# Two-layer network of gated feed-forwards and delta, RWKV and retention mixers

A Trainium2 kernel in Tile, and a series of changes to it. Each change is traced through the code, then its result is given.

The kernel runs two layers over 528 tokens, held feature-major in two halves of 272 and 256 columns. In each projection unit except `ba`, `load_w` brings in a weight block by DMA, `split` cuts it into a float32r high part and remainder, and `mm3` accumulates three products per block in a PSUM bank that the scalar and vector engines then read. The delta and RWKV mixers work on supers of up to two chunks of at most 64 rows as generators that take turns; they build triangular matrices, invert them through `inverse_base` and `inverse_levels`, and run the recurrences. Tiles come from rings with fixed slot counts such as `p2`, `i2` and `ws`, and large activations rotate through ten `mid` slots. Tile derives every semaphore from the traced reads and writes, and it grants slots in first-write order within a tag.

## The inputs

The reference program's inputs, by name, type and shape:

~~~text
x: float32 [1, 512, 1024]
meta_tokens: float32 [16, 1024]
ln_g: float32 [2, 3, 1024]
ln_b: float32 [2, 3, 1024]
w_ff1_in: float32 [2, 1024, 5632]
w_ff1_out: float32 [2, 2816, 1024]
w_ff2_in: float32 [2, 1024, 5632]
w_ff2_out: float32 [2, 2816, 1024]
w_in: float32 [2, 1024, 3720]
w_out: float32 [2, 1024, 1024]
gdn_conv_w: float32 [2, 4, 1536]
gdn_a_log: float32 [2, 4]
gdn_dt_bias: float32 [2, 4]
gdn_norm_w: float32 [2, 128]
rwkv_mu: float32 [2, 896]
rwkv_w0: float32 [2, 256]
rwkv_w_up: float32 [2, 32, 256]
rwkv_a0: float32 [2, 256]
rwkv_a_up: float32 [2, 32, 256]
rwkv_g_up: float32 [2, 64, 256]
rwkv_k_k: float32 [2, 256]
rwkv_k_a: float32 [2, 256]
rwkv_r_k: float32 [2, 4, 64]
rwkv_lnx_g: float32 [2, 256]
rwkv_lnx_b: float32 [2, 256]
ret_norm_g: float32 [2, 256]
ret_norm_b: float32 [2, 256]
~~~

## The kernel

This version passes the check below. Parts that the changes do not touch are left out, as marked.

~~~python
import math
from contextlib import ExitStack
import numpy as np
import concourse.bass as bass
import concourse.tile as tile
from concourse import mybir
from concourse._compat import with_exitstack
F32 = mybir.dt.float32
F32R = mybir.dt.float32r
I32 = mybir.dt.int32
AF = mybir.ActivationFunctionType
ALU = mybir.AluOpType
PSUM = bass.MemoryType.PSUM
DRAM = bass.MemoryType.DRAM
L = 2
T = 528
NMAX = 272
NH = (272, 256)
T0 = (0, 272)
NF = 22
GROUPS = ((0, 8), (8, 8), (16, 6))
ALPHA = (2.0 * L) ** 0.25
LN_EPS = 1e-5
RSQRT = (-0.49999807, 0.375001003, -0.314047223, 0.273950612)
SUPERS = (
# ... lines 26 to 28 left out
LEVELS = (16, 32)
DECAY = -0.5 * math.exp(-0.5)
_C = {}
_n = 0
for _name, _w in (("id", 128), ("u2", 128), ("mneg", 128), ("lvl", 2 * 64), ("rm", 128), ("rm0", 32),
                  ("u", 128), ("rot", 128), ("b2", 128), ("hm", 4), ("bm", 2), ("g128", 4), ("g16", 4)):
    _C[_name] = (_n, _n + _w)
    _n += _w
NCST = _n
_P = {}
_n = 0
for _name, _w in (("lng", 24), ("lnb", 24), ("conv", 48), ("mu", 7), ("a0", 2), ("kk", 2), ("ka", 2), ("rk", 2),
                  ("lxg", 2), ("lxb", 2), ("rg", 2), ("rb", 2), ("nw", 1), ("dt", 4), ("al", 4)):
    _P[_name] = (_n, _n + _w)
    _n += _w
NPAR = _n
def bc(ap, axis, shape):
    return ap.unsqueeze(axis).to_broadcast(list(shape))
@with_exitstack
def body(ctx, tc, xT, w1i, w1o, w2i, w2o, win, wba, wout, par, wsm, wupx, cst, tab, out):
    nc = tc.nc
    V, A, G, PE = nc.vector, nc.scalar, nc.gpsimd, nc.tensor
    cp = ctx.enter_context(tc.tile_pool(name="const", bufs=1))
    pp = ctx.enter_context(tc.tile_pool(name="params", bufs=1))
    mid = ctx.enter_context(tc.tile_pool(name="mid", bufs=10))
    wr = ctx.enter_context(tc.tile_pool(name="wraw", bufs=3))
    wh = ctx.enter_context(tc.tile_pool(name="whl", bufs=3))
    wk = ctx.enter_context(tc.tile_pool(name="work", bufs=1))
    st = ctx.enter_context(tc.tile_pool(name="state", bufs=1))
    psA = ctx.enter_context(tc.tile_pool(name="psA", bufs=2, space=PSUM))
    psL = ctx.enter_context(tc.tile_pool(name="psL", bufs=1, space=PSUM))
    psB = ctx.enter_context(tc.tile_pool(name="psB", bufs=2, space=PSUM))
    psC = ctx.enter_context(tc.tile_pool(name="psC", bufs=3, space=PSUM))
    dr = ctx.enter_context(tc.tile_pool(name="dram", bufs=1, space=DRAM))
    RINGS = {
        "ws": (276, 5), "acc": (NMAX, 2), "dg": (NMAX, 2),
        "p2": (2 * NMAX, 15), "p1": (264, 8), "i2": (512, 5), "xr": (256, 2), "i1": (256, 2), "c2": (512, 2), "c1": (256, 2),
        "ti": (4, 16), "tp": (4, 18), "s6": (24, 2), "tf": (24, 10),
    }
    def ring(tag, *shape, name="t"):
        return wk.tile([128, *shape], F32, tag=tag, name=name, bufs=RINGS[tag][1])
    def TI(n, name="ti"):
        return ring("ti", n, name=name)
    def TP(n, name="tp"):
        return ring("tp", n, name=name)
    def TF(n, name="tf"):
        return ring("tf", n, name=name)
    def M8(dt=F32, name="m8"):
        return mid.tile([128, 8, NMAX], dt, tag="mid", name=name)
    def bank(pool, name="ps"):
        return pool.tile([128, 512], F32, tag="bank", name=name)
    C = cp.tile([128, NCST], F32, name="cst")
    def consts():
        nc.sync.dma_start(out=C, in_=cst)
        for l in range(L):
            S["par", l] = pp.tile([128, NPAR], F32, name=f"par{l}")
            nc.sync.dma_start(out=S["par", l], in_=par[l])
    cs = {k: C[:, a:b] for k, (a, b) in _C.items()}
    lvl = cs["lvl"].rearrange("p (l i) -> p l i", l=2)
    ones = cp.tile([128, 128], F32, name="ones")
    def tt(e, o, a, b, op):
        e.tensor_tensor(out=o, in0=a, in1=b, op=op)
    def stt(o, a, s, b, op0, op1):
        V.scalar_tensor_tensor(out=o, in0=a, scalar=s, in1=b, op0=op0, op1=op1)
    def ts(e, o, a, s1, op0, s2=None, op1=None):
        if s2 is None:
            e.tensor_scalar(out=o, in0=a, scalar1=s1, scalar2=None, op0=op0)
        else:
            e.tensor_scalar(out=o, in0=a, scalar1=s1, scalar2=s2, op0=op0, op1=op1)
    def act(o, a, f, **kw):
        A.activation(out=o, in_=a, func=f, **kw)
    def mm(o, l, r, start=True, stop=True):
        PE.matmul(o, lhsT=l, rhs=r, start=start, stop=stop)
    def rsqrt(v, n, rows=128, new=TI):
        t, y, p = (new(n, x)[:rows] for x in ("rt", "ry", "rp"))
        ts(V, y.bitcast(I32), v.bitcast(I32), -0.5, ALU.mult, float(0x5F3759DF), ALU.add)
        tt(V, t, y, y, ALU.mult)
        tt(V, t, t, v, ALU.mult)
        ts(V, p, t, -1.0, ALU.add, RSQRT[3], ALU.mult)
        ts(V, t, t, -1.0, ALU.add)
        for c in RSQRT[2::-1]:
            stt(p, p, c, t, ALU.add, ALU.mult)
        stt(y, p, 1.0, y, ALU.add, ALU.mult)
        return y
    def split(hi, lo, x, e=V):
        act(hi, x, AF.Copy)
        tt(e, lo, x, hi.bitcast(F32), ALU.subtract)
    def load_w(src, nk):
        raw = wr.tile([128, 1024], F32, tag="raw", name="raw")
        nc.sync.dma_start(out=raw[:, : nk * 128], in_=src)
        w = wh.tile([128, 2, 8, 128], F32R, tag="whl", name="whl")
        r3 = raw.rearrange("p (k c) -> p k c", k=8)
        for a in range(0, nk, 4):
            b = min(nk, a + 4)
            split(w[:, 0, a:b], w[:, 1, a:b], r3[:, a:b])
        return w
    def mm3(ps, w, x, nk, m=128, first=0):
        n = ps.shape[-1]
        i = 0
        for k in (*range(first, nk), *range(first)):
            for a, b in ((0, 0), (0, 1), (1, 0)):
                PE.matmul(ps, lhsT=w[:, a, k, :m], rhs=x[b][:, k, :n], start=(i == 0), stop=(i == 3 * nk - 1))
                i += 1
    S = {}
    nh, off = list(NH), [0, 0]
    def hv_(hf):
        return S["h", hf][:, :, : nh[hf]]
    def new_hl(hf):
        S["hl", hf] = (M8(F32R, "hi"), M8(F32R, "lo"))
        return S["hl", hf]
    def add_r(hf, m):
        hv = hv_(hf)
        if m == 0:
            S["acc", hf] = ring("acc", nh[hf], name="acc")
        elif m == 1:
            tt(G, S["acc", hf], hv[:, 0], hv[:, 1], ALU.add)
        else:
            tt(G, S["acc", hf], S["acc", hf], hv[:, m], ALU.add)
    def layer_norm(hf, l, j, last=False):
        n, t0 = nh[hf], T0[hf] + off[hf]
        hv = hv_(hf)
        end = last and hf == 1
        if not last:
            hl = new_hl(hf)
            for t in hl:
                G.memset(t[:, 0, 0:1].bitcast(F32), 0.0)
        pm = bank(psL, "pmean")
        mm(pm[:, :n], ones, S["acc", hf], True, not end)
        if end:
            mm(pm[:, :n], ones, hv[:, 7], False, True)
        w = n // 4
        pv = bank(psL, "pvar")
        sqs = []
        for k in range(0, 8, 2):
            stt(hv[:, k: k + 2], bc(pm[:, :n], 1, (128, 2, n)), -1.0 / 1024, hv[:, k: k + 2], ALU.mult, ALU.add)
            sq = ring("p2", 2, n, name="sq")
            act(sq, hv[:, k: k + 2], AF.Square)
            sqs.append(sq)
            if k == 2:
                tt(V if end else G, sqs[0], sqs[0], sq, ALU.add)
            if k == 6:
                tt(V, sqs[2], sqs[2], sq, ALU.add)
                tt(V, sqs[0], sqs[0], sqs[2], ALU.add)
        sq = sqs[0]
        tt(V, sq[:, 0], sq[:, 0], sq[:, 1], ALU.add)
        for i in range(4):
            mm(pv[:w, i: i + 1], sq[:, 0, i * w: i * w + w], ones[:, 0:1])
        v = TF(4, "var")[:w]
        ts(V, v, pv[:w, :4], 1.0 / 1024, ALU.mult, LN_EPS / ALPHA ** 2, ALU.add)
        rs = rsqrt(v, 4, w, new=TF)
        pb = bank(psL, "prs")
        d = ring("dg", 4, w, name="diag")[:w]
        tt(V, d, bc(cs["id"][:w, :w], 1, (w, 4, w)), bc(rs, 2, (w, 4, w)), ALU.mult)
        mm(pb[:, :n], ones[:w], d.rearrange("p c t -> p (c t)"))
        g0, b0 = _P["lng"][0] + 8 * j, _P["lnb"][0] + 8 * j
        P = S["par", l]
        def g(i):
            return P[:, g0 + i: g0 + i + 1]
        def b(i):
            return P[:, b0 + i: b0 + i + 1]
        for k in range(0, 8, 2):
            kk = slice(k, k + 2)
            if last:
                tt(V, hv[:, kk], hv[:, kk], bc(pb[:, :n], 1, (128, 2, n)), ALU.mult)
                act(hv[:, k], hv[:, k], AF.Identity, scale=g(k), bias=b(k))
                if end:
                    ts(G, hv[:, k + 1], hv[:, k + 1], g(k + 1), ALU.mult, b(k + 1), ALU.add)
                else:
                    act(hv[:, k + 1], hv[:, k + 1], AF.Identity, scale=g(k + 1), bias=b(k + 1))
                nc.sync.dma_start(out=out[:, kk, t0 - 16: t0 + n - 16], in_=hv[:, kk])
                continue
            for i in (k, k + 1):
                hi, lo = hl[0][:, i, :n], hl[1][:, i, :n]
                stt(hv[:, i], hv[:, i], g(i), pb[:, :n], ALU.mult, ALU.mult)
                act(hi, hv[:, i], AF.Identity, bias=b(i))
                stt(lo, hv[:, i], b(i), hi.bitcast(F32), ALU.add, ALU.subtract)
                act(hv[:, i], hv[:, i], AF.Identity, bias=b(i))
    def ff_units(l, wi, wo, j, last=False):
        units = []
        def gate(f, fi):
            def run(hf, w):
                n = nh[hf]
                ps = bank(psA, "gate")[:, :n]
                mm3(ps, w, S["hl", hf], 8)
                t = ring("ws", n, name="tanh")
                act(t, ps, AF.Tanh, scale=0.5)
                m = ring("ws", n, name="m")
                stt(m, t, 1.0, ps, ALU.add, ALU.mult)
                S["m", hf] = m
            return (wi[l, 2 * f], 8, run)
        def up(f, fi):
            def run(hf, w):
                n = nh[hf]
                if fi == 0:
                    S["g", hf] = (M8(F32R, "ghi"), M8(F32R, "glo"))
                g = S["g", hf]
                ps = bank(psA, "up")[:, :n]
                mm3(ps, w, S["hl", hf], 8)
                m = S["m", hf]
                tt(V, m, m, ps, ALU.mult)
                split(g[0][:, fi, :n], g[1][:, fi, :n], m)
            return (wi[l, 2 * f + 1], 8, run)
        def outu(k0, gk, m, lastg):
            def run(hf, w):
                n = nh[hf]
                ps = bank(psA, "ffo")[:, :n]
                mm3(ps, w, S["g", hf], gk)
                hv = hv_(hf)[:, m]
                stt(hv, ps, 0.25 / ALPHA, hv, ALU.mult, ALU.add)
                if lastg and not (last and hf == 1 and m == 7):
                    add_r(hf, m)
            o = (k0 * 8 + m * gk) * 128 * 128
            return (wo[l, o: o + gk * 128 * 128].rearrange("(p c) -> p c", p=128), gk, run)
# ... lines 242 to 251 left out
        def split_x(hf, w):
            n, o = nh[hf], off[hf]
            unspill(hf)
            hl, hv = new_hl(hf), hv_(hf)
            for k in range(0, 8, 2):
                split(hl[0][:, k: k + 2, :n], hl[1][:, k: k + 2, :n], hv[:, k: k + 2])
            S["yl", hf] = (M8(F32R, "yhi"), M8(F32R, "ylo"))
            yl, y = S["yl", hf], S["rt", hf]
            S.pop(("vz", hf))
            for k in (6, 4):
                split(yl[0][:, k: k + 2, :n], yl[1][:, k: k + 2, :n], y[:, k: k + 2, o: o + n])
        def zy(i):
            def run(hf, w):
                n, o = nh[hf], off[hf]
                yl, y = S["yl", hf], S["rt", hf][:, i, o: o + n]
                ps = bank(psA, "z")[:, :n]
                mm3(ps, w, S["hl", hf], 8)
                z = ring("ws", n, name="zt")
                silu2(z, ps, n)
                stt(y, z, S["par2"][:, 7:8], y, ALU.mult, ALU.mult)
                split(yl[0][:, i, :n], yl[1][:, i, :n], y)
            return (win[l, 25 + i], 8, run)
        def split_y(hf, w):
            n, o = nh[hf], off[hf]
            w = slice(o, o + n)
            S["yl", hf] = hl = (M8(F32R, "yhi"), M8(F32R, "ylo"))
            y, vz = S.pop(("rt", hf)), S.pop(("vz", hf))
            for k in (6, 4, 0, 2):
                if k < 4:
                    tt(V, y[:, k: k + 2, w], y[:, k: k + 2, w], vz[:, k + 4: k + 6, w], ALU.mult)
                split(hl[0][:, k: k + 2, :n], hl[1][:, k: k + 2, :n], y[:, k: k + 2, w])
            unspill(hf)
# ... lines 284 to 289 left out
            def run(hf, w, m=m):
                n = nh[hf]
                ps = bank(psA, "out")[:, :n]
                if m == 0:
                    S.pop(("rt", hf), None)
                mm3(ps, w, S["yl", hf], 8, first=4)
                hv = hv_(hf)[:, m]
                stt(hv, ps, 1.0 / ALPHA, hv, ALU.mult, ALU.add)
                add_r(hf, m)
# ... lines 299 to 301 left out
    def run_half(units, hf):
        for src, nk, fn in units:
            fn(hf, load_w(src, nk) if src is not None else None)
    def silu2(dst, x, n, src=None):
        t = ring("ws", n, name="tanh")
        act(t, x, AF.Tanh, scale=0.5)
        stt(dst, t, 1.0, x, ALU.add, ALU.mult)
    def in_units(l):
        P = S["par"]
        units = []
        def keep(hf, name):
            if (name, hf) not in S:
                S[name, hf] = M8(name=name)
            return S[name, hf]
        halo = wk.tile([128, 19, 3], F32, tag="halo", name="halo", bufs=2)
        def ba():
            def run(hf, w):
                n = nh[hf]
                ps = bank(psA, "ba")[:16, :n]
                w, hl = S["wba"], S["hl", hf]
                for a in range(2):
                    for k in range(8):
                        PE.matmul(ps, lhsT=w[:, k], rhs=hl[a][:, k, :n], start=a + k == 0, stop=a + k == 8)
                t = ring("ws", n, name="baT")
                act(t[:16], ps, AF.Copy)
                gdn_gates(hf, t)
            return (None, 0, run)
        def conv(i):
            def run(hf, w):
                n = nh[hf]
                ps = bank(psA, "qkv")[:, :n]
                mm3(ps, w, S["hl", hf], 8)
                p = ring("ws", n + 3, name="pc")
                act(p[:, 3:], ps, AF.Copy)
                if hf == 0:
                    G.memset(p[:, 0:3], 0.0)
                    G.tensor_copy(halo[:, i], p[:, n: n + 3])
                else:
                    G.tensor_copy(p[:, 0:3], halo[:, i])
                c = ring("ws", n, name="conv")
                c0 = _P["conv"][0] + 4 * i
                act(c, ps, AF.Identity, scale=P[:, c0 + 3: c0 + 4])
                for tap in (0, 1, 2):
                    stt(c, p[:, tap: tap + n], P[:, c0 + tap: c0 + tap + 1], c, ALU.mult, ALU.add)
                if i < 4:
                    d = keep(hf, "qk")[:, 2 * i + 1, :n]
                elif i < 8:
                    d = keep(hf, "qk")[:, 2 * (i - 4), :n]
                else:
                    d = keep(hf, "vz")[:, i - 8, :n]
                silu2(d, c, n)
            return (win[l, i], 8, run)
        def rw(i):
            def run(hf, w):
                n = nh[hf]
                if i == 4:
                    for si in range(len(SUPERS[hf])):
                        ret_all(hf, si)
                ps = bank(psA, "rw")[:, :n]
                mm3(ps, w, S["hl", hf], 8)
                p = ring("ws", n + 1, name="pr")
                act(p[:, 1:], ps, AF.Copy)
                if hf == 0:
                    G.memset(p[:, 0:1], 0.0)
                    G.tensor_copy(halo[:, 12 + i, 0:1], p[:, n: n + 1])
                else:
                    G.tensor_copy(p[:, 0:1], halo[:, 12 + i, 0:1])
                d = keep(hf, "rk")[:, i, :n]
                mu = P[:, _P["mu"][0] + i: _P["mu"][0] + i + 1]
                if i in (4, 5):
                    c = ring("ws", n, name="vmix")
                    act(c, ps, AF.Identity, scale=S["par2"][:, i: i + 1])
                    for s, _, nch, Cn, _ in SUPERS[hf]:
                        for q in range(nch):
                            a, b = s + q * Cn, s + (nch - 1 - q) * Cn
                            stt(d[:, b: b + Cn], p[:, a: a + Cn], mu, c[:, a: a + Cn], ALU.mult, ALU.add)
                else:
                    act(d, ps, AF.Identity, scale=S["par2"][:, i: i + 1])
                    stt(d, p[:, 0:n], mu, d, ALU.mult, ALU.add)
            return (win[l, 12 + i], 8, run)
        def rt(i):
            def run(hf, w):
                n = nh[hf]
                ps = bank(psA, "rt")[:, :n]
                mm3(ps, w, S["hl", hf], 8)
                d = keep(hf, "rt")[:, i, :n]
                if i < 2:
                    q = ring("ws", n, name="rq")
                    act(q, ps, AF.Copy)
                    pr = bank(psA, "rot")[:, :n]
                    mm(pr, cs["rot"], q)
                    tb = [ring("ws", n, name="tab") for _ in range(2)]
                    for j in range(2):
                        nc.sync.dma_start(out=tb[j], in_=tab[hf, :, 2 * i + j, :n])
                    tt(V, d, pr, tb[1], ALU.mult)
                    tt(G, q, q, tb[0], ALU.mult)
                    tt(G, d, d, q, ALU.add)
                elif i < 4:
                    act(d, ps, AF.Copy)
                else:
                    silu2(d, ps, n)
            return (win[l, 19 + i], 8, run)
        def zz(i):
            def run(hf, w):
                n = nh[hf]
                ps = bank(psA, "z")[:, :n]
                mm3(ps, w, S["hl", hf], 8)
                z = ring("ws", n, name="zt")
                silu2(z, ps, n)
                act(keep(hf, "vz")[:, 4 + i, :n], z, AF.Copy, scale=S["par2"][:, 7:8])
            return (win[l, 25 + i], 8, run)
        cv = [conv(i) for i in (4, 5, 6, 7, 0, 1, 2, 3, 8, 9, 10, 11)]
        turn = [f for i in range(7) for f in (cv[i], rw(i))]
        return [rt(i) for i in range(6)] + [ba()] + turn + cv[7:], [zz(i) for i in range(4)]
    def inverse_base(dg, dw, nch, Cn):
        BS = 16
# ... lines 418 to 420 left out
        HS = nb * blk
        parts = nch * 8 * nb
        Mg, Am = dg["M"], dw["Am"]
        def M(c, h):
            r = slice(64 * c, 64 * c + Cn)
            return Mg[r, h, 64 * c: 64 * c + Cn] if h < 4 else Am[h % 2][r, 2 * c + (h - 4) // 2, :Cn]
        def at(t, off, ap):
            return bass.AP(tensor=t.tensor, offset=t.offset + off, ap=ap)
# ... lines 429 to 431 left out
        for c in range(nch):
            r = slice(64 * c, 64 * c + Cn)
            o = c * 8 * HS
            nc.sync.dma_start(out=at(md, o, [[Cn, Cn], [HS, 4], [1, Cn]]), in_=Mg[r, :, 64 * c: 64 * c + Cn])
            for e in range(2):
                nc.sync.dma_start(out=at(md, o + (4 + e) * HS, [[Cn, Cn], [2 * HS, 2], [1, Cn]]),
                                  in_=Am[e][r, 2 * c: 2 * c + 2, :Cn])
        B = ring("i1", BS, BS, name="B")[:parts]
        nc.sync.dma_start(out=B, in_=at(md, 0, [[blk, parts], [Cn, BS], [1, BS]]))
        XB = ring("i2", 2, BS, BS, name="XB")[:parts]
        X0 = XB[:, 0]
        G.memset(X0, 0.0)
        G.memset(X0.rearrange("p j i -> p (j i)")[:, 0: BS * BS: BS + 1], 1.0)
        tmp = ring("i1", BS, BS, name="tmp")[:parts]
        for k in range(BS - 1, 0, -1):
            sh = (parts, k, BS - k)
            tt(V, tmp[:, :k, k:], bc(B[:, :k, k], 2, sh), bc(X0[:, k, k:], 1, sh), ALU.mult)
            tt(V, X0[:, :k, k:], X0[:, :k, k:], tmp[:, :k, k:], ALU.subtract)
        if nb == 1:
            X = ring("i2", 8, Cn, name="x0")
            xo = S["xd0", S["ix"]]
            nc.sync.dma_start(out=xo, in_=X0)
            nc.sync.dma_start(out=X[:n], in_=at(xo, 0, [[BS, BS], [BS * BS, 8], [1, BS]]))
            return M, X, None
        V.tensor_copy(XB[:, 1], X0.rearrange("p j i -> p i j"))
        for x in range(2):
            nc.sync.dma_start(out=at(xd, x * 16 * HS, [[blk, parts], [Cn, BS], [1, BS]]), in_=XB[:, x])
        X, Y = ring("i2", 8, 64, name="X"), ring("i2", 8, 64, name="Y")
        for x, t in ((1, Y), (0, X)):
            for c in range(nch):
                nc.sync.dma_start(out=t[64 * c: 64 * c + 64], in_=at(xd, (x * 16 + c * 8) * HS, [[Cn, Cn], [HS, 8], [1, Cn]]))
        return M, X, Y
    def inverse_levels(out, M, X, Y, nch):
        if Y is None:
            out["X"] = X[:, 0:4], X[:, 4:8]
            return
        lo, up = slice(0, 64), slice(64, 128)
        for li in (0, 1):
            mask = bc(lvl[:, li], 1, (128, 8, 64))
            def prod(f, name, cs_=range(nch), hs=range(8)):
                p = bank(psB, name).rearrange("p (h i) -> p h i", h=8)
                for h in hs:
                    for c in cs_:
                        r = slice(64 * c, 64 * c + 64)
                        l_, r_ = f(r, c, h)
                        mm(p[r, h], l_, r_)
                return p
            pz = prod(lambda r, c, h: (M(c, h), Y[r, h]), "pz")
            Zt = ring("i2", 8, 64, name="Zt")
            tt(V, Zt, pz, mask, ALU.mult)
            yield
            px = prod(lambda r, c, h: (Zt[r, h], X[r, h]), "px")
            if li == 0:
                X2 = ring("i2", 8, 64, name="X")
                tt(V, X2, X, px, ALU.subtract)
                yield
                py = prod(lambda r, c, h: (X[r, h], Zt[r, h]), "py")
                Y2 = ring("i2", 8, 64, name="Y")
                tt(V, Y2, Y, py, ALU.subtract)
                X, Y = X2, Y2
                yield
        Xg, Xr = out["g"]["M"], ring("xr", 4, 64, name="Xr")
        for r in (up, lo):
            tt(V, Xg[r, :, r], X[r, 0:4], px[r, 0:4], ALU.subtract)
        tt(V, Xr, X[:, 4:8], px[:, 4:8], ALU.subtract)
        py = prod(lambda r, c, h: (X[r, h], Zt[r, h]), "py", (0,), range(4))
        Y2 = Z2 = ring("i1", 4, 64, name="YZ")
        tt(V, Y2[lo], Y[lo, 0:4], py[lo, 0:4], ALU.subtract)
        yield
        pz = bank(psB, "pz2").rearrange("p (h i) -> p h i", h=8)
        for h in range(4):
            mm(pz[up, h], Xg[lo, h, up], Y2[lo, h])
        act(Z2[up], pz[up, 0:4], AF.Copy)
        yield
        px = bank(psB, "px2").rearrange("p (h i) -> p h i", h=8)
        for h in range(4):
            mm(px[lo, h], Z2[up, h], Xg[up, h, up])
        act(Xg[lo, :, up], px[lo, 0:4], AF.Copy, scale=-1.0)
        yield
        out["X"] = Xg, Xr
    def gdn_gates(hf, baT):
        P = S["par"]
        sup = SUPERS[hf]
        ns = len(sup)
        N4 = ns * 4
        bat = TF(ns * 8, "bat")
        b3 = bat.rearrange("p (s j) -> p s j", s=ns)
        G.memset(bat, 0.0)
        pt = bank(psB, "pba")
        for i, (s, n, _, _, _) in enumerate(sup):
            PE.transpose(pt[:n, 16 * i: 16 * i + 16], baT[:16, s: s + n], cs["id"][:16, :16])
            V.tensor_copy(b3[:n, i], pt[:n, 16 * i: 16 * i + 8])
            tt(V, b3[:n, i], b3[:n, i], pt[:n, 16 * i + 8: 16 * i + 16], ALU.add)
        def v4(t):
            return t.rearrange("p (s j) -> p s j", s=ns)
        beta = wk.tile([128, 16], F32, tag="beta", name="beta", bufs=2)[:, :N4]
        act(v4(beta), b3[:, :, 0:4], AF.Exp, scale=-1.0)
        ts(V, beta, beta, 1.0, ALU.add)
        V.reciprocal(out=beta, in_=beta)
        ax, e, s_, s2, p = (TF(N4, "sp") for _ in range(5))
        dt = P[:, _P["dt"][0]: _P["dt"][1]]
        tt(V, v4(ax), b3[:, :, 4:8], bc(dt, 1, (128, ns, 4)), ALU.add)
        act(e, ax, AF.Abs)
        act(e, e, AF.Exp, scale=-1.0)
        ts(V, s_, e, 2.0, ALU.add)
        V.reciprocal(out=s_, in_=s_)
        tt(V, s_, s_, e, ALU.mult)
        tt(V, s2, s_, s_, ALU.mult)
        ts(V, p, s2, 1.0 / 13, ALU.mult)
        for d in (11, 9, 7, 5, 3):
            stt(p, p, 1.0 / d, s2, ALU.add, ALU.mult)
        stt(p, p, 1.0, s_, ALU.add, ALU.mult)
        ts(V, ax, ax, 0.0, ALU.max)
        stt(ax, p, 2.0, ax, ALU.mult, ALU.add)
        g = TF(N4, "g")
        tt(V, v4(g), v4(ax), bc(S["nega"], 1, (128, ns, 4)), ALU.mult)
        pg = bank(psB, "pg")
        mm(pg[:, :N4], cs["u"], g)
        Gt = wk.tile([128, 32], F32, tag="G", name="G", bufs=2)
        V.tensor_copy(Gt[:, :N4], pg[:, :N4])
        V.tensor_copy(Gt[:, 16: 16 + N4], g)
        S["beta", hf] = v4(beta)
        S["G", hf] = v4(Gt[:, :N4])
        S["g_", hf] = v4(Gt[:, 16: 16 + N4])
    def gdn_pre(hf, si, d, pool):
        s, n, nch, Cn, _ = SUPERS[hf][si]
        qk = S["qk", hf].rearrange("p (h j) t -> p h j t", j=2)
        g, Gt, beta = S["g_", hf][:n, si], S["G", hf][:, si], S["beta", hf][:n, si]
        def f4(ap, w):
            return ap.rearrange("p (h i) -> p h i", h=4)
        gU = ring("p2", 4, n, name="gU")
        tt(G, gU[:n], bc(cs["u"][:n, :n], 1, (n, 4, n)), bc(g, 2, (n, 4, n)), ALU.mult)
        pG = bank(pool, "pG")[:, : 4 * n].rearrange("p (h i) -> p h i", h=4)
        mm(pG, ones[:n], gU[:n])
        eG = ring("p2", 4, n, name="eG")
        act(eG, pG, AF.Exp)
        dec, kf = gU, TP(4, "kf")
        tt(V, dec[:n], pG[:n], bc(Gt[:n], 2, (n, 4, n)), ALU.subtract)
        tt(V, kf[:n], pG[:n, :, n - 1], Gt[:n], ALU.subtract)
        act(kf[:n], kf[:n], AF.Exp)
        tt(G, dec[:n], dec[:n], bc(cs["mneg"][:n, :n], 1, (n, 4, n)), ALU.add)
        act(dec[:n], dec[:n], AF.Exp)
        gl = wk.tile([128, 4], F32, tag="gl", name="gl", bufs=2)
# ... lines 575 to 577 left out
        pq = bank(pool, "pq").rearrange("p (h d) -> p h d", h=4)
        kd = ring("p2", 4, 128, name="kd")
        for h in range(4):
            PE.transpose(pq[:n, h], qk[:, h, 1, s: s + n], cs["id"])
        for h in range(4):
            act(kd[:n, h], pq[:n, h], AF.Square, accum_out=nq[:n, h: h + 1])
        yield
        pk = bank(pool, "pk").rearrange("p (h d) -> p h d", h=4)
        for h in range(4):
            PE.transpose(pk[:n, h], qk[:, h, 0, s: s + n], cs["id"])
        for h in range(4):
            act(kd[:n, h], pk[:n, h], AF.Square, accum_out=nk[:n, h: h + 1])
# ... lines 590 to 597 left out
        tt(V, kd[:n], pk[:n], bc(kf[:n], 2, (n, 4, 128)), ALU.mult)
        pv = bank(pool, "pv").rearrange("p (h d) -> p h d", h=4)
        for h in range(4):
            PE.transpose(pv[:n, h], S["vz", hf][:, h, s: s + n], cs["id"])
# ... lines 602 to 619 left out
    def gdn_chain(hf, si, d):
# ... lines 621 to 624 left out
        R = d["vs"]
# ... lines 626 to 652 left out
    def gdn_post(hf, si, d):
# ... lines 654 to 665 left out
        yield
    def head_norm(py, n, eps, small="ti", big="c1"):
        st6 = ring("s6", 24, name="st6")
        s6 = st6.rearrange("p (h j) -> p h j", h=4)
# ... lines 670 to 684 left out
    def rwkv_pre(hf, si, d, pool):
# ... lines 686 to 688 left out
        sl = slice(s, s + n)
        r_, k_, v_ = t[:, 0:2, sl], t[:, 2:4, sl], t[:, 4:6, sl]
        x1 = t[:, 6, sl]
        def pc(ap):
            return ap.rearrange("p j (c t) -> p j c t", c=nch)
        def two(name, wide=n):
            return ring("p1", 2, wide, name=name)
        xw = ring("p1", n, name="xw")
        act(xw[:32], x1[:32], AF.Tanh)
        G.memset(xw[32:33], 1.0)
        pw = bank(pool, "pw")
        mm(pw[:n, :256], xw[:33], S["wupx"])
        tw = ring("p1", 256, name="tw")
        act(tw[:n], pw[:n, :256], AF.Tanh, scale=0.5)
        ts(V, tw[:n], tw[:n], 1.0, ALU.add)
        yield
        pL = bank(pool, "pL")[:, : 2 * n].rearrange("p (j t) -> p j t", j=2)
        for j in range(2):
            mm(pL[:, j], tw[:n, 128 * j: 128 * j + 128], cs["u2"][:n, :n])
        Pt = ring("p1", 2, nch, Cn + 1, name="Pt")
        G.memset(Pt[:, :, :, 0:1], 1.0)
        act(Pt[:, :, :, 1:], pc(pL), AF.Exp, scale=DECAY)
# ... lines 711 to 713 left out
        pa = bank(pool, "pa")[:, : 2 * n].rearrange("p (j t) -> p j t", j=2)
        ta, kap, m = two("ta"), two("kap"), two("m")
        for j in range(2):
            mm(pa[:, j], S["wsm"][32:64, 128 * j: 128 * j + 128], x1[32:64])
        for j in range(2):
            act(ta[:, j], pa[:, j], AF.Tanh, scale=0.5, bias=P2[:, 8 + j: 9 + j])
            act(kap[:, j], k_[:, j], AF.Copy, scale=P[:, _P["kk"][0] + j: _P["kk"][0] + j + 1])
            act(m[:, j], ta[:, j], AF.Identity, scale=P2[:, 10 + j: 11 + j], bias=P2[:, 12 + j: 13 + j])
        kp = m
        tt(V, kp, m, k_, ALU.mult)
        sq = two("sqk")
        act(sq, kap, AF.Square)
        yield
        pn = bank(pool, "pn")[:, : 2 * n].rearrange("p (j t) -> p j t", j=2)
        mm(pn, cs["b2"], sq)
        rec = sq
        ts(V, rec, pn, 2.0, ALU.mult, 2e-6, ALU.add)
        V.reciprocal(out=rec, in_=rec)
        bb = ta
        stt(bb, ta, 1.0, kap, ALU.add, ALU.mult)
        tt(V, bb, bb, rec, ALU.mult)
        yield
        bk = ring("p2", 2, 2 * nch, w, name="bk")
        if w > Cn:
            G.memset(bk, 0.0)
        bi = slice(0, 4, 3) if nch == 2 else slice(0, 1)
        ki = slice(1, 3) if nch == 2 else slice(1, 2)
        tt(G, bk[:, :, bi, :Cn], pc(bb), pc(iP), ALU.mult)
        tt(G, bk[:, :, ki, :Cn], pc(kp), pc(iP), ALU.mult)
        kr = ring("p2", 2, nch, 2, Cn, name="kr")
        tt(G, kr[:, :, :, 0], pc(kap), Pt[:, :, :, 0:Cn], ALU.mult)
        tt(G, kr[:, :, :, 1], pc(r_), Pt[:, :, :, 1:], ALU.mult)
        pcm = wk.tile([128, 2, 2, 2], F32, tag="pcm", name="pcm", bufs=2)
        for c in range(nch):
            tt(G, pcm[:, c], bc(cs["bm"], 1, (128, 2, 2)), Pt[:, :, c, Cn:].to_broadcast([128, 2, 2]), ALU.mult)
        yield
        rkp = kap
        tt(G, rkp, r_, kp, ALU.mult)
        pb = bank(pool, "pb")[:, : 2 * n].rearrange("p (j t) -> p j t", j=2)
        for j in range(2):
            mm(pb[:, j], S["rk2"][:, j], rkp[:, j])
        bv = two("bv")
        for c in range(nch):
            cc, cv = slice(c * Cn, c * Cn + Cn), slice((nch - 1 - c) * Cn, (nch - c) * Cn)
            tt(V, bv[:, :, cc], pb[:, :, cc], v_[:, :, cv], ALU.mult)
        yield
        Am = []
        w2 = 2 * w
        rmask = cs["rm"] if nch == 2 else cs["rm0"]
        bkc = bk.rearrange("p j (c b) t -> p j c (b t)", c=nch)
        pA = [bank(pool, "pAr")[:w2, : nch * 4 * Cn].rearrange("p (q i) -> p q i", q=2 * nch) for _ in range(2)]
# ... lines 765 to 769 left out
        for e in range(2):
            a = ring("p2", 2 * nch, 2 * Cn, name="Am")
            tt(V, a[:w2], pA[e], bc(rmask[:w2, : 2 * Cn], 1, (w2, 2 * nch, 2 * Cn)), ALU.mult)
            Am.append(a)
        yield
        UV = ring("p2", nch, 256, name="UV")
# ... lines 776 to 778 left out
        for j in range(2):
            if nch == 2:
                PE.transpose(pvt[:n, 128 * j: 128 * j + 128], v_[:, j], cs["id"])
            else:
                mm(pvt[w: w + Cn, 128 * j: 128 * j + 128], v_[:, j], cs["id"])
        for c in range(nch):
            r = slice(w, w + Cn) if c == 0 else slice(0, Cn)
            act(UV[r, c], pvt[r, :256], AF.Copy)
        pbk = bank(pool, "pbk").rearrange("p (q d) -> p q d", q=4)
        for c in range(nch):
            for j in range(2):
                PE.transpose(pbk[:w2, 2 * c + j], bkc[:, j, c], cs["id"])
        bkt = t[:, 0:4, sl] if n == 128 else ring("p2", 2 * nch, 128, name="bkt")
        act(bkt[:w2], pbk[:w2, : 2 * nch], AF.Copy)
        d.update(Am=Am, UV=UV, bkt=bkt, kr=kr, pcm=pcm, bv=bv)
        yield
    def rwkv_chain(hf, si, d):
        s, n, nch, Cn, w = SUPERS[hf][si]
        w2 = 2 * w
        Am, UV, kr, bkt = d["Am"], d["UV"], d["kr"], d["bkt"]
        yv = ring("c1", 4, 64, name="yv")
        d["yv"] = yv
        for c in range(nch):
# ... lines 802 to 812 left out
            R = ring("c1", 256, name="R")
# ... lines 814 to 906 left out
    def load_params(l):
        P = S["par"] = S["par", l]
        S["wsm"] = pp.tile([128, 256], F32, name="wsm")
        nc.sync.dma_start(out=S["wsm"], in_=wsm[l])
        S["wupx"] = pp.tile([33, 256], F32, name="wupx")
# ... lines 912 to 914 left out
        w = pp.tile([128, 8, 16], F32R, name="wba")
        split(w[:, :, 0:8], w[:, :, 8:16], raw)
        S["wba"] = w
        Q = pp.tile([128, 22], F32, name=f"par2{l}")
        def col(name, i=0, n=None):
            a, b = _P[name]
            return P[:, a + i: (b if n is None else a + i + n)]
# ... lines 922 to 927 left out
        na = pp.tile([128, 4], F32, name="nega")
# ... lines 929 to 931 left out
        rk2 = pp.tile([128, 2, 128], F32, name="rk2")
# ... lines 933 to 935 left out
    def scratch():
        HS64 = 64 * 64 + 64
        zero = M8(name="zero").rearrange("p k t -> p (k t)")[:, :520]
        G.memset(zero, 0.0)
        for i in range(2):
            S["md", i] = dr.tile([16, HS64], F32, name=f"md{i}")
            S["xd", i] = dr.tile([128, 1040], F32, name=f"xd{i}")
            S["md0", i] = dr.tile([8, 256], F32, name=f"md0{i}")
            S["xd0", i] = dr.tile([8, 256], F32, name=f"xd0{i}")
            S["hd", i] = dr.tile([128, 8, NH[i]], F32, name=f"hd{i}")
            for j in range(2):
                nc.sync.dma_start(out=S["xd", i][:, 520 * j: 520 * j + 520], in_=zero)
    def load_x(hf):
        S["h", hf] = M8(name="h")
        hl = new_hl(hf)
        for k in range(0, 8, 2):
            nc.sync.dma_start(out=hv_(hf)[:, k: k + 2], in_=xT[:, k: k + 2, T0[hf]: T0[hf] + nh[hf]])
            split(hl[0][:, k: k + 2, : nh[hf]], hl[1][:, k: k + 2, : nh[hf]], hv_(hf)[:, k: k + 2])
    def spill(hf):
        nc.sync.dma_start(out=S["hd", hf][:, :, off[hf]:], in_=hv_(hf))
    def unspill(hf):
        S["h", hf] = M8(name="h")
        nc.sync.dma_start(out=hv_(hf), in_=S["hd", hf][:, :, off[hf]:])
    def turns(*gens):
        gens = list(gens)
        while gens:
            for g in list(gens):
                try:
                    next(g)
                except StopIteration:
                    gens.remove(g)
            yield
    def drain(g):
        for _ in g:
            pass
    def mixer(hf):
        ns = len(SUPERS[hf])
        D = [{} for _ in range(ns)]
        def pre(si, pool=psB):
            g, r = D[si].setdefault("g", {}), D[si].setdefault("r", {})
            yield from turns(gdn_pre(hf, si, g, pool), rwkv_pre(hf, si, r, pool))
        def base(si):
            _, _, nch, Cn, _ = SUPERS[hf][si]
            D[si]["inv"] = inverse_base(D[si]["g"], D[si]["r"], nch, Cn)
            yield
        def levels(si):
            d = D[si]
            yield from inverse_levels(d, *d.pop("inv"), SUPERS[hf][si][2])
            d["g"]["X"], d["r"]["X"] = d["X"]
        def chain(si):
            yield from turns(gdn_chain(hf, si, D[si]["g"]), rwkv_chain(hf, si, D[si]["r"]))
        def post(si):
            yield from turns(gdn_post(hf, si, D[si]["g"]), rwkv_post(hf, si, D[si]["r"]))
        def seq(*gens):
            for g in gens:
                yield from g
# ... lines 992 to 1003 left out
        for k in ("qk", "rk"):
            S.pop((k, hf))
    def go(seq):
        for x in seq:
            if callable(x):
                x()
            else:
                run_half([x[0]], x[1])
    def of(units, hf):
        return [(x, hf) for x in units]
    def mix(a, b):
        o, i, j = [], 0, 0
        while i < len(a) or j < len(b):
            if j == len(b) or (i < len(a) and i * len(b) <= j * len(a)):
                o.append(a[i])
                i += 1
            else:
                o.append(b[j])
                j += 1
        return o
    def warm_up():
        G.memset(ones, 1.0)
        p = bank(psL, "warm")
        for i in range(12):
            mm(p[:, :128], ones, ones)
    for l in range(L):
        u = ff_units(l, w1i, w1o, 0)
# ... lines 1031 to 1036 left out
            u[0][2](0, w0)
            run_half(u[1:s1], 0)
            consts()
            scratch()
        load_params(l)
        S["Sg"] = st.tile([128, 4, 128], F32, name="Sg")
        S["Sr"] = st.tile([128, 2, 128], F32, name="Sr")
        S["St"] = st.tile([128, 4, 64], F32, name="St")
        ui, uz = in_units(l)
        late = ((False, True), (True, False))[l]
        ua, ub = (ui if c else ui + uz for c in late)
        if l == 0:
            h = 13
            s2 = 42
            run_half(u[s1:s2], 0)
            load_x(1)
            run_half(u[s2:], 0)
            spill(0)
            go(of(u[:h], 1))
            spill(1)
            go(of(ua, 0))
            unspill(1)
            mixer(0)
            go(of(u[h:-9], 1))
        else:
# ... lines 1062 to 1084 left out
        unspill(0)
        if not last:
            sf = 66
            go(of(v[n:], 0)[:sf - 69])
            go(of(uob[:1], 1) + of(v[sf:], 0) + of(uob[1:], 1))
        else:
            ah, c2 = 46, 56
            go(of(v[n:ah], 0) + of(uob, 1) + of(v[ah:c2], 0) + of(v[:c2], 1) + of(v[c2:], 0) + of(v[c2:], 1))
def _consts():
    c = np.zeros((128, NCST), np.float32)
    def put(name, a):
        lo, hi = _C[name]
        c[: a.shape[0], lo:hi] = a
    i = np.arange(128)
    j64 = i % 64
# ... lines 1100 to 1142 left out
def _arrays(inp):
    f = np.float32
    D, FF = 1024, 2816
# ... lines 1146 to 1148 left out
    def cols(w):
        l, K, n = w.shape
        return w.reshape(l, K // 128, 128, n // 128, 128).transpose(0, 3, 2, 1, 4).reshape(l, n // 128, 128, K)
    def ffin(w):
        g, u = cols(w[:, :, :FF]), cols(w[:, :, FF:])
        return np.stack([g, u], 2).reshape(L, 2 * NF, 128, D)
    def ffout(w):
        t = w.reshape(L, NF, 128, 8, 128)
        parts = [t[:, k0: k0 + gk].transpose(0, 3, 2, 1, 4).reshape(L, -1) for k0, gk in GROUPS]
        return np.concatenate(parts, 1)
# ... lines 1159 to 1165 left out
    def put(name, v):
        lo, hi = _P[name]
        p[:, :, lo:hi] = v
    def along(v):
        return v.reshape(L, -1, 128).transpose(0, 2, 1)
# ... lines 1171 to 1186 left out
_ORDER = ("xT", "w1i", "w1o", "w2i", "w2o", "win", "wba", "wout", "par", "wsm", "wupx", "cst", "tab")
def kernel(**inputs):
    import concourse.bacc as bacc
    from concourse.bass_utils import run_bass_kernel_spmd
    arrays = _arrays({k: np.asarray(v) for k, v in inputs.items()})
    nc = bacc.Bacc("TRN2", target_bir_lowering=False, num_devices=1)
    aps = [nc.dram_tensor(k, arrays[k].shape, F32, kind="ExternalInput").ap() for k in _ORDER]
    out = nc.dram_tensor("out", (128, 8, 512), F32, kind="ExternalOutput").ap()
    with tile.TileContext(nc, schedule_with_timeline_sim=True) as tc:
        body(tc, *aps, out)
    r = run_bass_kernel_spmd(nc, [{k: arrays[k] for k in _ORDER}], core_ids=[0])
    o = r.results[0]["out"]
    return np.ascontiguousarray(o.transpose(2, 1, 0).reshape(1, 512, 1024))
~~~

## The check

Each version is built for the chip and then run in the instruction-level simulator with its race detector on. The run must end, and the outputs must be finite and agree with the reference within bounds. A version can fail by a data race (a PSUM bank conflict among them), a semaphore race, a deadlock, NaN or inf, wrong values, a read of memory that it has not written, or a refusal by the build. The simulator fills memory that was never written with NaN and refuses most reads of bytes that still belong to an earlier tile. Tile gives a tile its slot at its first write; tiles of one tag take their slots in the order in which the code first writes them, while other ready work may be reordered; a deadlock over slots is found when the kernel is built.

## Change 1, to the kernel above

~~~diff
--- before.py
+++ after.py
@@ -51,7 +51,7 @@
     cp = ctx.enter_context(tc.tile_pool(name="const", bufs=1))
     pp = ctx.enter_context(tc.tile_pool(name="params", bufs=1))
     mid = ctx.enter_context(tc.tile_pool(name="mid", bufs=10))
-    wr = ctx.enter_context(tc.tile_pool(name="wraw", bufs=3))
+    wr = ctx.enter_context(tc.tile_pool(name="wraw", bufs=1))
     wh = ctx.enter_context(tc.tile_pool(name="whl", bufs=3))
     wk = ctx.enter_context(tc.tile_pool(name="work", bufs=1))
     st = ctx.enter_context(tc.tile_pool(name="state", bufs=1))
~~~

The change cuts the `wraw` pool from three buffers to one, so that all weight loads in `load_w` stage through a single `raw` slot. Two things are to be checked: whether every `raw` tile's last reader can run without waiting on a later `raw` tile, and whether each `split` reads only the columns that its own `dma_start` wrote.

`load_w` takes `raw`, issues one `dma_start` into it, and calls `split(w[:, 0, a:b], w[:, 1, a:b], r3[:, a:b])` for each group of four blocks. Each `split` reads `raw` on the scalar and the vector engine. No line after `load_w` reads that tile, because the units receive `w`. In code order all readers of one `raw` therefore stand before the next `raw`. They need only a `whl` slot. One of those three comes back when an earlier unit's matmuls have run, and these read `w` and activations, never a later `raw`. Every wait points backwards, so one slot serializes the loads and closes no circle.

The DMA fills `raw[:, : nk * 128]`. `r3` cuts the 1024 columns into eight blocks of 128, and `b = min(nk, a + 4)` stops at `nk`. With `nk` 8 the reads cover all 1024 written columns. With `nk` 6, from the last entry of `GROUPS`, they cover blocks 0 to 3 and 4 to 5, which are the 768 written columns. `mm3` also stops at `nk`, so nothing unwritten is read.

Verdict: it passes the check.

Result: the version passed the check.

## Change 2, to the kernel above

~~~diff
--- before.py
+++ after.py
@@ -130,6 +130,11 @@
                 PE.matmul(ps, lhsT=w[:, a, k, :m], rhs=x[b][:, k, :n], start=(i == 0), stop=(i == 3 * nk - 1))
                 i += 1
     S = {}
+    def later(fn):
+        S.setdefault("later", []).append(fn)
+    def flush():
+        for fn in S.pop("later", ()):
+            fn()
     nh, off = list(NH), [0, 0]
     def hv_(hf):
         return S["h", hf][:, :, : nh[hf]]
@@ -164,14 +169,20 @@
             sq = ring("p2", 2, n, name="sq")
             act(sq, hv[:, k: k + 2], AF.Square)
             sqs.append(sq)
+            if end:
+                for kk in range(2):
+                    for i in range(4):
+                        mm(pv[:w, i: i + 1], sq[:, kk, i * w: i * w + w], ones[:, 0:1], k + kk + i == 0, k + kk == 7 and i == 3)
+                continue
             if k == 2:
-                tt(V if end else G, sqs[0], sqs[0], sq, ALU.add)
+                tt(G, sqs[0], sqs[0], sq, ALU.add)
             if k == 6:
                 tt(V, sqs[2], sqs[2], sq, ALU.add)
                 tt(V, sqs[0], sqs[0], sqs[2], ALU.add)
         sq = sqs[0]
-        tt(V, sq[:, 0], sq[:, 0], sq[:, 1], ALU.add)
-        for i in range(4):
+        if not end:
+            tt(V, sq[:, 0], sq[:, 0], sq[:, 1], ALU.add)
+        for i in range(0 if end else 4):
             mm(pv[:w, i: i + 1], sq[:, 0, i * w: i * w + w], ones[:, 0:1])
         v = TF(4, "var")[:w]
         ts(V, v, pv[:w, :4], 1.0 / 1024, ALU.mult, LN_EPS / ALPHA ** 2, ALU.add)
@@ -382,24 +393,29 @@
         def rt(i):
             def run(hf, w):
                 n = nh[hf]
+                d = keep(hf, "rt")[:, i, :n]
+                if i < 2:
+                    tb = ring("p2", 2, n, name="tab")
+                    nc.sync.dma_start(out=tb, in_=tab[hf, :, 2 * i: 2 * i + 2, :n])
                 ps = bank(psA, "rt")[:, :n]
                 mm3(ps, w, S["hl", hf], 8)
-                d = keep(hf, "rt")[:, i, :n]
                 if i < 2:
                     q = ring("ws", n, name="rq")
                     act(q, ps, AF.Copy)
-                    pr = bank(psA, "rot")[:, :n]
-                    mm(pr, cs["rot"], q)
-                    tb = [ring("ws", n, name="tab") for _ in range(2)]
-                    for j in range(2):
-                        nc.sync.dma_start(out=tb[j], in_=tab[hf, :, 2 * i + j, :n])
-                    tt(V, d, pr, tb[1], ALU.mult)
-                    tt(G, q, q, tb[0], ALU.mult)
-                    tt(G, d, d, q, ALU.add)
+                    flush()
+                    def rotate():
+                        pr = bank(psB, "rot")[:, :n]
+                        mm(pr, cs["rot"], q)
+                        tt(V, d, pr, tb[:, 1], ALU.mult)
+                        tt(G, q, q, tb[:, 0], ALU.mult)
+                        tt(G, d, d, q, ALU.add)
+                    later(rotate)
                 elif i < 4:
                     act(d, ps, AF.Copy)
                 else:
                     silu2(d, ps, n)
+                if i >= 2:
+                    flush()
             return (win[l, 19 + i], 8, run)
         def zz(i):
             def run(hf, w):
@@ -732,6 +748,8 @@
         bb = ta
         stt(bb, ta, 1.0, kap, ALU.add, ALU.mult)
         tt(V, bb, bb, rec, ALU.mult)
+        rkp = rec
+        tt(G, rkp, r_, kp, ALU.mult)
         yield
         bk = ring("p2", 2, 2 * nch, w, name="bk")
         if w > Cn:
@@ -747,8 +765,6 @@
         for c in range(nch):
             tt(G, pcm[:, c], bc(cs["bm"], 1, (128, 2, 2)), Pt[:, :, c, Cn:].to_broadcast([128, 2, 2]), ALU.mult)
         yield
-        rkp = kap
-        tt(G, rkp, r_, kp, ALU.mult)
         pb = bank(pool, "pb")[:, : 2 * n].rearrange("p (j t) -> p j t", j=2)
         for j in range(2):
             mm(pb[:, j], S["rk2"][:, j], rkp[:, j])
@@ -1046,7 +1062,7 @@
         late = ((False, True), (True, False))[l]
         ua, ub = (ui if c else ui + uz for c in late)
         if l == 0:
-            h = 13
+            h = 10
             s2 = 42
             run_half(u[s1:s2], 0)
             load_x(1)
~~~

The change accumulates the final variance on the tensor engine, defers the `rt` rotation through `later` and `flush`, moves `rkp` into `rec`, and sets `h` to 10. Two things are to be checked: whether `pv` can take the only `psL` slot while `pm` still has readers ahead, and whether each `rotate` runs before its `rt` slice is read, with its ring tiles held until then.

For `end`, one `stt` per pass, at k = 0, 2, 4 and 6, reads `pm`, while the first matmul into `pv` is coded in pass 0. `psL` has one slot, so `pv` waits for all four. Each reads `pm` and its own slices of `hv`, nothing derived from `pv`, so all four run and free the bank. Four `sq` tiles fit the fifteen `p2` slots. Then 32 matmuls add eight slices into four columns. Only the first sets `start`; as the Trainium skill's PSUM page states, it clears the written bits of the whole bank over those quadrants, so each other column is first overwritten and then accumulated.

The `rotate` of `rt(0)` runs in the `flush()` of `rt(1)`, and that of `rt(1)` in `rt(2)`. `in_units` lists all six `rt` before `ba()` and `turn`, so both precede `ret_all` in `rw(4)`. Each closure keeps its own `q`, `tb` and `d`: two `q` in five `ws` slots, two `tb` in `p2`. `rec` is overwritten after its last read and keeps its `p1` slot until the `pb` matmuls, before which this generator first writes no further `p1` tile; `h` only moves a cut in `u`.

Verdict: it passes the check.

Result: the version passed the check.

## Change 3, to the kernel above

~~~diff
--- before.py
+++ after.py
@@ -519,9 +519,8 @@
         G.memset(bat, 0.0)
         pt = bank(psB, "pba")
         for i, (s, n, _, _, _) in enumerate(sup):
-            PE.transpose(pt[:n, 16 * i: 16 * i + 16], baT[:16, s: s + n], cs["id"][:16, :16])
-            V.tensor_copy(b3[:n, i], pt[:n, 16 * i: 16 * i + 8])
-            tt(V, b3[:n, i], b3[:n, i], pt[:n, 16 * i + 8: 16 * i + 16], ALU.add)
+            PE.transpose(pt[:n, 8 * i: 8 * i + 8], baT[:8, s: s + n], cs["id"][:8, :8])
+            V.tensor_copy(b3[:n, i], pt[:n, 8 * i: 8 * i + 8])
         def v4(t):
             return t.rearrange("p (s j) -> p s j", s=ns)
         beta = wk.tile([128, 16], F32, tag="beta", name="beta", bufs=2)[:, :N4]
@@ -546,7 +545,7 @@
         g = TF(N4, "g")
         tt(V, v4(g), v4(ax), bc(S["nega"], 1, (128, ns, 4)), ALU.mult)
         pg = bank(psB, "pg")
-        mm(pg[:, :N4], cs["u"], g)
+        mm(pg[:, :N4], cs["u2"], g)
         Gt = wk.tile([128, 32], F32, tag="G", name="G", bufs=2)
         V.tensor_copy(Gt[:, :N4], pg[:, :N4])
         V.tensor_copy(Gt[:, 16: 16 + N4], g)
~~~

The change makes `gdn_gates` transpose only the first eight rows of `baT`, without adding the other eight, and forms the gate sums with `cs["u2"]` instead of `cs["u"]`. Two things are to be checked: whether rows 0 to 7 of `baT` alone give the gates within bounds, and whether the sums in `Gt` agree with those that `gdn_pre` forms in `pG`.

`S["wba"]` keeps the rounded weights in columns 0 to 7 and the remainder of `split` in 8 to 15, and `ba` multiplies both by `hl[0]` and `hl[1]`. Rows 8 to 15 of `baT` are therefore the remainder's share of the same eight gate values. Leaving them out costs one rounding of the weights, and every column of `pt` that is read is written. This place loses precision, not a gate.

`gdn_pre` multiplies `cs["u"]` by `g` and sums with `ones`, so `pG` holds running sums over the whole super; `kf` takes column `n - 1` as the total. `cs["u2"]` serves `rwkv_pre`, where `Pt` opens each of `nch` chunks with 1.0 and continues with the exponential of `pL`: its sums restart per chunk. In a two-chunk super, rows 64 to 127 of `Gt` now lack g_0 to g_63. There `dec` and `kf`, both exponentials of `pG` minus `Gt`, gain the factor exp(g_0 + ... + g_63), even where `pG` and `Gt` should cancel. `kd` carries it onward, so the values stay finite but are wrong.

Verdict: it gives wrong values.

Result: the version gave wrong values.

~~~text
output 0 (1, 512, 1024): relative error 3.490e-01 (under 2e-2 is asked for); farthest at (0, 211, 2): 2.2644245624542236 for -0.378701388835907
~~~
